# A change to a kernel

A Trainium2 kernel in Tile. Each change is traced through the code before it is run; then its result is given, and at the end why.

## The inputs

From the reference program:

~~~python
D_MODEL = 1024
BATCH = 1
SEQ = 1024
DEPTH = 1
CTX_LEN = 256
GRID_W = 64
MLA_HEADS = 8
NOPE_DIM = 64
ROPE_DIM = 32
V_DIM = 64
QK_DIM = NOPE_DIM + ROPE_DIM
Q_LORA = 256
KV_LORA = 128
MLA_WIDTH = MLA_HEADS * V_DIM
F_GROUPS = 4
F_GROUP_DIM = 128
F_WIDTH = F_GROUPS * F_GROUP_DIM
D_MIX = MLA_WIDTH + F_WIDTH
IN_SPLITS = (Q_LORA, KV_LORA, ROPE_DIM, MLA_WIDTH, F_WIDTH, F_WIDTH)
D_IN = sum(IN_SPLITS)
ROPE_BASE = 10000.0
Q_BLOCK = 128
LN_EPS = 1e-6
DEEPNORM_ALPHA = (2.0 * DEPTH) ** 0.25
DEEPNORM_BETA = (8.0 * DEPTH) ** -0.25
kernel_name = "hybrid_mla_fnet_prefix_block"
_drawn_inputs = setup_inputs
def setup_inputs(seed: int = 0) -> dict:
    key = jax.random.key(seed)
    ks = jax.random.split(key, 20)
    f32 = jnp.float32
    nrm = lambda k, shape, s: jax.random.normal(k, shape, f32) * s
    return {
        "x": nrm(ks[0], (BATCH, SEQ, D_MODEL), 1.0),
        "c": nrm(ks[1], (BATCH, D_MODEL), 1.0),
        "ctx": nrm(ks[2], (BATCH, CTX_LEN, D_MODEL), 1.0),
        "c_ctx": nrm(ks[3], (D_MODEL,), 1.0),
        "w_ada": nrm(ks[4], (DEPTH, D_MODEL, 3 * D_MODEL), 0.5 * D_MODEL ** -0.5),
        "b_ada": nrm(ks[5], (DEPTH, 3 * D_MODEL), 0.02),
        "w_in": nrm(ks[6], (DEPTH, D_MODEL, D_IN), D_MODEL ** -0.5),
        "b_in": nrm(ks[7], (DEPTH, D_IN), 0.02),
        "q_norm_g": 1.0 + nrm(ks[8], (DEPTH, Q_LORA), 0.02),
        "w_q_up": nrm(ks[9], (DEPTH, Q_LORA, MLA_HEADS * QK_DIM), Q_LORA ** -0.5),
        "kv_norm_g": 1.0 + nrm(ks[10], (DEPTH, KV_LORA), 0.02),
        "w_kv_up": nrm(ks[11], (DEPTH, KV_LORA, MLA_HEADS * (NOPE_DIM + V_DIM)), KV_LORA ** -0.5),
        "w_fourier": nrm(ks[12], (DEPTH, F_WIDTH, F_WIDTH), F_WIDTH ** -0.5),
        "b_fourier": nrm(ks[13], (DEPTH, F_WIDTH), 0.02),
        "w_out": nrm(ks[14], (DEPTH, D_MIX, D_MODEL), DEEPNORM_BETA * D_MIX ** -0.5),
        "b_out": nrm(ks[15], (DEPTH, D_MODEL), 0.02),
        "post_ln_g": 1.0 + nrm(ks[16], (DEPTH, D_MODEL), 0.02),
        "post_ln_b": nrm(ks[17], (DEPTH, D_MODEL), 0.02),
    }
def setup_inputs(seed=0):
    import zlib
    import numpy as np
    out = dict(_drawn_inputs(seed))
    spreads = {}
    factors = {'ctx': 8.0,
     'c_ctx': 8.0,
     'b_ada': 8.0,
     'b_in': 8.0,
     'q_norm_g': 8.0,
     'w_q_up': 8.0,
     'kv_norm_g': 8.0,
     'w_kv_up': 3.114,
     'b_fourier': 64.0,
     'b_out': 22.193,
     'post_ln_g': 7.963,
     'post_ln_b': 8.226}
    for name, (base, spread) in spreads.items():
        noise = np.random.default_rng([zlib.crc32(name.encode()), seed]).standard_normal(out[name].shape)
        drawn = base * np.exp(spread * noise) if base else spread * noise
        out[name] = __import__('jax').numpy.asarray(drawn.astype(out[name].dtype))
    for name, factor in factors.items():
        out[name] = (out[name] * factor).astype(out[name].dtype)
    return out
~~~

## The kernel

This version passes the check below. Parts that the changes do not touch are left out, as marked.

~~~python
import math
from contextlib import ExitStack
import numpy as np
import concourse.bass as bass
import concourse.tile as tile
from concourse import mybir
from concourse.masks import make_identity
from concourse._compat import with_exitstack
F32 = mybir.dt.float32
F32R = mybir.dt.float32r
F16 = mybir.dt.float16
I32 = mybir.dt.int32
AF = mybir.ActivationFunctionType
ALU = mybir.AluOpType
AX = mybir.AxisListType
ET = mybir.EngineType
PSUM = bass.MemoryType.PSUM
P = 128
D = 1024
T = 1024
TC = 256
HEADS = 8
QK = 96
EPS = 1e-6
ALPHA = 2.0 ** 0.25
SCALE = 1.0 / math.sqrt(QK)
NU4 = int('30')
PVT = '1' == '1'
RP = '0' == '1'
MAN = 'PVAGS'
ON_PE = set()
KCUT = ((0, 1, 2, 3), (4, 5, 6, 7), (8, 9))
SEQ = "h0' s S0b f ga S0a P0 S1a P1 S1c S0c m0 l0' gv S1b c0 x1' h1' t0 Ra m1 Rv x0 c1 t1 l1' f ga gv".split()
PVL = eval('[[0,1,2,3,4],[5,6,7,8,9]]')
TABP = eval('(("to", 0),)')
HI_CUTS = (((0, 1280, 'a'),), ((0, 1280, 'a'),))
LO_CUTS = (((0, 1280, 'p'),), ((0, 1280, 'p'),))
RBE = 'p'
GME = 'p'
SEQ2 = "h0' S0b f ga S0a E P0 S1a P1 S1c S0c m0 l0' gv S1b c0 x1' h1' t0 Ra m1 Rv x0 c1 t1 l1' f ga gv s s E s s E s s E".split()
NSEQ2 = int('30')
NLAST = int('28')
HI_LAST = HI_CUTS
LO_LAST = LO_CUTS
INSIDE = ((4, 18, 20, True), (5, 28, 31, False), (6, 29, 31, False), (7, 30, 31, False), (0, 31, 32, False), (1, 32, 32, False))
NHI = int('8')
EB = int('3')
FT = eval("{'k': [0, 0, 1], 'q': [1, 2], 'r': 4, 'p': [5, 5], 'v': [11, 14, 15, 16, 17], 'g': 29}")
ETB = int('3')
LAG = int('2')
EHB = int('3')
BP = False
BQ = {"0": False, "1": True, "v": "v"}['0']
BV = False
BACC = {'dynamic_dma_scratch_size': int('1024')}
LIFT = 15.0 * math.log(2.0)
@with_exitstack
def tile_hybrid_block(ctx: ExitStack, tc: tile.TileContext, a, out, dbg=None):
    nc = tc.nc
    const = ctx.enter_context(tc.tile_pool(name="const", bufs=1))
    big = ctx.enter_context(tc.tile_pool(name="big", bufs=NU4))
    small = ctx.enter_context(tc.tile_pool(name="small", bufs=2))
    def u4(shape, dt, name):
        return big.tile(shape, dt, tag="u4", name=name)
    def u5(shape, dt, name):
        return pools["e"].tile(shape, dt, tag="E", name=name, bufs=EB)
    pools = {}
    def tr(name):
        return pools["tr"].tile([P, 512], F32, tag="tr", name=name)
    def split(hi, lo, src, eng=None):
        nc.gpsimd.tensor_scalar(out=hi, in0=src, scalar1=1.0, scalar2=0.0, op0=ALU.mult, op1=ALU.add)
        (eng or nc.vector).tensor_tensor(out=lo, in0=src, in1=hi.bitcast(F32), op=ALU.subtract)
    rest = []
    def hi_v(hi, lo, src):
        nc.vector.tensor_scalar(out=hi, in0=src, scalar1=1.0, scalar2=0.0, op0=ALU.mult, op1=ALU.add)
        rest.append((hi, lo, src))
    def lo_v():
        hi, lo, src = rest.pop()
        nc.vector.tensor_tensor(out=lo, in0=src, in1=hi.bitcast(F32), op=ALU.subtract)
    def value(hi):
        return hi.bitcast(F32) if hi.dtype == F32R else hi
    def split_ps(hi, lo, ps, scale=None):
        if scale is None:
            nc.scalar.activation(out=hi, in_=ps, func=AF.Copy)
            nc.vector.tensor_tensor(out=lo, in0=ps, in1=value(hi), op=ALU.subtract)
        else:
            nc.scalar.activation(out=hi, in_=ps, func=AF.Copy, scale=scale)
            nc.vector.scalar_tensor_tensor(out=lo, in0=ps, scalar=scale, in1=value(hi),
                                           op0=ALU.mult, op1=ALU.subtract)
    def rsqrt(y, v, n):
        hv = small.tile([P, n], F32, tag="rs_v", name="rs_v")
        t = small.tile([P, n], F32, tag="rs_t", name="rs_t")
        nc.scalar.activation(out=t, in_=v, func=AF.Sqrt, bias=eps)
        nc.vector.tensor_scalar(out=hv, in0=v, scalar1=EPS, scalar2=-0.5, op0=ALU.add, op1=ALU.mult)
        nc.vector.reciprocal(out=y, in_=t)
        if n == 1:
            nc.vector.scalar_tensor_tensor(out=t, in0=y, scalar=hv, in1=y, op0=ALU.mult, op1=ALU.mult)
        else:
            nc.vector.tensor_tensor(out=t, in0=y, in1=y, op=ALU.mult)
            nc.vector.tensor_tensor(out=t, in0=t, in1=hv, op=ALU.mult)
        nc.vector.scalar_tensor_tensor(out=y, in0=t, scalar=1.5, in1=y, op0=ALU.add, op1=ALU.mult)
    def ln_stats(mv, xt):
        st = small.tile([P, 2, 6], F32, tag="bn", name="bn")
        for i in range(2):
            nc.vector.bn_stats(out=st[:, i, :], in_=xt[:, i * 512:(i + 1) * 512])
        nc.vector.bn_aggr(out=mv, in_=st)
    def dump(name, ap):
        if dbg is not None and name in dbg:
            nc.sync.dma_start(out=dbg[name], in_=ap)
    def mm3(ps, pairs, start=True):
        n = len(pairs)
        for i, (sh, sl, mh, ml) in enumerate(pairs):
            nc.tensor.matmul(ps, lhsT=sh, rhs=mh, start=(start and i == 0), stop=False)
            nc.tensor.matmul(ps, lhsT=sh, rhs=ml, start=False, stop=False)
            nc.tensor.matmul(ps, lhsT=sl, rhs=mh, start=False, stop=(i == n - 1))
    cols = const.tile([P, 51], F32, name="cols")
    nc.sync.dma_start(out=cols, in_=a["cols"])
    cc, bada, bfm, qg, kg, bfo = (cols[:, c0:c1] for c0, c1 in ((0, 16), (16, 32), (32, 44), (44, 46), (46, 47), (47, 51)))
    lift = const.tile([P, 1], F32, name="lift")
    nc.vector.memset(lift, LIFT)
    eps = const.tile([P, 1], F32, name="eps")
    nc.vector.memset(eps, EPS)
    ident = const.tile([P, P], F32, name="ident")
    make_identity(nc, ident)
    sel4 = const.tile([P, 4], F32, name="sel4")
    nc.vector.tensor_tensor(out=sel4[:, 0:2], in0=ident[:, 0:2], in1=ident[:, 32:34], op=ALU.add)
    nc.vector.tensor_tensor(out=sel4[:, 2:4], in0=ident[:, 64:66], in1=ident[:, 96:98], op=ALU.add)
    tr_ctx, ps_ctx, start_ctx = ExitStack(), ExitStack(), ExitStack()
    pools["tr"] = tr_ctx.enter_context(tc.tile_pool(name="ps_tr", bufs=3, space=PSUM, reuse_waits="tile"))
    pools["mm"] = ps_ctx.enter_context(tc.tile_pool(name="ps_mm", bufs=5, space=PSUM, reuse_waits="tile"))
    init = start_ctx.enter_context(tc.tile_pool(name="init", bufs=int("18"), reuse_waits="tile"))
    sc32 = init.tile([P, 8, 32], F32, tag="sc32", name="sc32", bufs=1)
    nc.vector.memset(sc32, 0.0)
    nc.scalar.activation(out=sc32[:, :, 0:2], in_=cc.rearrange("p (k t) -> p k t", t=2), func=AF.Silu)
    def i4(shape, name):
        return init.tile(shape, F32, tag="i4", name=name)
    def mm(name):
        return pools["mm"].tile([P, 512], F32, tag="mm", name=name)
    x_t = [None] * 8
    def load_x(t):
        x_t[t] = i4([P, D], f"x{t}")
        nc.sync.dma_start(out=x_t[t], in_=a["x"][t * P:(t + 1) * P, :])
    w_in = a["w_in"].rearrange("(k p) c -> p k c", p=P)
    class WBlock:
        def __init__(self, col, late=False):
            self.late, self.col, self.hi, self.lo, self.raw = late, col, [None] * 8, [None] * 8, [None] * 2
        def load(self):
            for kh in range(2):
                self.load_half(kh)
        def load_half(self, kh):
            raw = i4([P, 4, 256], f"wr{self.col}_{kh}") if self.late else u4([P, 4, 256], F32, f"wr{self.col}_{kh}")
            nc.sync.dma_start(out=raw, in_=w_in[:, 4 * kh:4 * kh + 4, self.col:self.col + 256])
            self.raw[kh] = raw
        def split(self, kh, act=False, k0=0, k1=4):
            if k0 == 0:
                self.parts = (u4([P, 4, 256], F32R, f"wh{self.col}_{kh}"),
                              u4([P, 4, 256], F32R, f"wl{self.col}_{kh}"))
            hi, lo = self.parts
            (split_ps if act else split)(hi[:, k0:k1], lo[:, k0:k1], self.raw[kh][:, k0:k1])
            for k in range(k0, k1):
                self.hi[4 * kh + k] = hi[:, k, :]
                self.lo[4 * kh + k] = lo[:, k, :]
    class WPack:
        def __init__(self, col):
            self.col, self.raw = col, {}
            self.blocks = [WBlock(col + 256 * b) for b in range(3)]
        def load(self, kh, i):
            raw = self.raw[kh, i] = u4([P, 4, 256], F32, f"wr{kh}{i}")
            for k in range(4):
                b0, b1 = max(0, 4 * i - 3 * k), min(3, 4 * i + 4 - 3 * k)
                if b0 < b1:
                    p0 = 3 * k + b0 - 4 * i
                    nc.sync.dma_start(out=raw[:, p0:p0 + b1 - b0, :].rearrange("p b c -> p (b c)"),
                                      in_=w_in[:, 4 * kh + k, self.col + 256 * b0:self.col + 256 * b1])
        def split(self, kh, i, how=None, p0=0, p1=4):
            if p0 == 0:
                self.parts = (u4([P, 4, 256], F32R, f"wh{kh}{i}"), u4([P, 4, 256], F32R, f"wl{kh}{i}"))
            hi, lo = self.parts
            (how or split)(hi[:, p0:p1], lo[:, p0:p1], self.raw[kh, i][:, p0:p1])
            for p in range(p0, p1):
                k, b = divmod(4 * i + p, 3)
                self.blocks[b].hi[4 * kh + k] = hi[:, p, :]
                self.blocks[b].lo[4 * kh + k] = lo[:, p, :]
    mod = const.tile([P, 8, 4], F32, name="mod")
    w_mod = a["w_ada"].rearrange("(k p) (s c) -> p k s c", p=P, s=3)
    GROUPS = [(i,) for i in range(8)]
    ada, ada_ps, ada_rows = {}, {}, {}
    def load_group(g):
        n = P * len(GROUPS[g])
        kk = 512 // n
        c0 = P * GROUPS[g][0]
        for k0 in range(0, 8, kk):
            w = i4([P, kk, 2, n], f"wada{g}_{k0}")
            for j in range(2):
                nc.sync.dma_start(out=w[:, :, j], in_=w_mod[:, k0:k0 + kk, j, c0:c0 + n])
            for i in range(kk):
                ada[g, k0 + i] = w[:, i]
    def ada_mms(g):
        n = P * len(GROUPS[g])
        ps = ada_ps[g] = tr(f"ada{g}")
        for c in range(4):
            for j in range(4):
                k = 2 * c + j % 2
                nc.tensor.matmul(ps[32 * j:32 * j + 32, 0:n], lhsT=sc32[:, k, :], rhs=ada[g, k][:, j // 2],
                                 start=(c == 0), stop=(c == 3), tile_position=(0, 32 * j))
        row = small.tile([P, 256], F32, tag="h", name="row", bufs=4)
        nc.scalar.activation(out=row[:, 0:n], in_=ps[:, 0:n], func=AF.Copy)
        ada_rows[g] = row
    def ada_out(g):
        row, pt, m = ada_rows[g], ada_ps[g][:, 256:264], len(GROUPS[g])
        for i in range(m):
            nc.tensor.matmul(pt[:, 4 * i:4 * i + 4], lhsT=row[:, i * P:(i + 1) * P], rhs=sel4, start=True, stop=True)
        pv = pt[:, 0:4 * m].rearrange("p (i j) -> p i j", j=4)
        d0 = GROUPS[g][0]
        dts = slice(d0, d0 + m)
        nc.vector.tensor_tensor(out=mod[:, dts, 0:2], in0=pv[:, :, 0:2],
                                in1=bada[:, d0:d0 + m].unsqueeze(2).to_broadcast([P, m, 2]), op=ALU.add)
        nc.vector.scalar_tensor_tensor(out=mod[:, dts, 2:4], in0=pv[:, :, 2:4], scalar=1.0,
                                       in1=bada[:, 8 + d0:8 + d0 + m].unsqueeze(2).to_broadcast([P, m, 2]),
                                       op0=ALU.add, op1=ALU.add)
    def norm_factors(tiles, which, mv=None):
        n = len(tiles)
        if mv is None:
            mv = small.tile([P, n, 2], F32, tag="mv", name=f"mv_{which}")
            for i, t in enumerate(tiles):
                ln_stats(mv[:, i, :], t)
        nm = small.tile([P, n], F32, tag="nm", name=f"nm_{which}")
        nc.vector.tensor_scalar_mul(nm, mv[:, :, 0], -1.0)
        rs = small.tile([P, n], F32, tag="rs", name=f"rs_{which}")
        rsqrt(rs, mv[:, :, 1], n)
        return nm, rs
    def layer_norm(tiles, which, engines=("v",)):
        layer_norm_apply(tiles, norm_factors(tiles, which), engines)
    def layer_norm_apply(tiles, factors, engines=("v",), cs=slice(0, D)):
        nm, rs = factors
        for i, t in enumerate(tiles):
            eng = {"v": nc.vector, "g": nc.gpsimd}[engines[i % len(engines)]]
            eng.tensor_scalar(out=t[:, cs], in0=t[:, cs], scalar1=nm[:, i:i + 1], scalar2=rs[:, i:i + 1],
                              op0=ALU.add, op1=ALU.mult)
    def modulate(tiles, dt, which, hi, lo):
        n = len(tiles) * P
        pt = tr(f"h{which}_{dt}")
        for i, t in enumerate(tiles):
            nc.tensor.transpose(pt[:, i * P:(i + 1) * P], t[:, dt * P:(dt + 1) * P], ident)
        h = small.tile([P, 512], F32, tag="h", name="h", bufs=4)
        nc.scalar.activation(out=h[:, :n], in_=pt[:, :n], func=AF.Identity,
                             scale=mod[:, dt, 2 + which:3 + which], bias=mod[:, dt, which:which + 1])
        split(hi, lo, h[:, :n])
    hT = {}
    GATES = [(8, 1440, 0), (8, 1440 + 256, 1), (0, 416, 0), (0, 416 + 256, 1)]
# ... lines 251 to 253 left out
    def fm_mms(ps, w, m, half, ks, parts=range(3)):
        cs = slice(m * P, (m + 1) * P)
        for k in ks:
            h = hT[k, half]
            for p in parts:
                nc.tensor.matmul(ps, lhsT=(w.hi, w.lo, w.hi)[p][k][:, cs], rhs=h[:, p // 2],
                                 start=(k == 0 and p == 0), stop=(k == 7 and p == 2))
    fps, xps, xnT = {}, {}, {}
    def x_tr(half, dt, ts=range(4)):
        if ts[0] == 0:
            xps[half, dt] = tr(f"x{half}_{dt}")
        pt = xps[half, dt]
        for t in ts:
            nc.tensor.transpose(pt[:, t * P:(t + 1) * P], x_t[4 * half + t][:, dt * P:(dt + 1) * P], ident)
    def x_out(half, dt):
        if (half, dt // 2) not in xnT:
            shape, name = [P, 2, 512], f"xnT{half}{dt // 2}"
            xnT[half, dt // 2] = i4(shape, name) if half else u4(shape, F32, name)
        nc.scalar.activation(out=xnT[half, dt // 2][:, dt % 2], in_=xps[half, dt], func=AF.Copy)
    def xT(half, dt):
        x_tr(half, dt)
        x_out(half, dt)
    def h_tile(half, dt):
        if half == 1 and dt < NHI:
            hh = hT[dt, half] = init.tile([P, 2, 512], F32R, tag="i4", name=f"h{half}{dt}")
        else:
            hh = hT[dt, half] = u4([P, 2, 512], F32R, f"h{half}{dt}")
        xt, sc, sh = xnT[half, dt // 2][:, dt % 2], mod[:, dt, 2:3], mod[:, dt, 0:1]
        h = small.tile([P, 512], F32, tag="h", name="h", bufs=4)
        nc.scalar.activation(out=hh[:, 0], in_=xt, func=AF.Identity, scale=sc, bias=sh)
        nc.gpsimd.tensor_scalar(out=h, in0=xt, scalar1=sc, scalar2=sh, op0=ALU.mult, op1=ALU.add)
        nc.vector.tensor_tensor(out=hh[:, 1], in0=h, in1=hh[:, 0].bitcast(F32), op=ALU.subtract)
    def h_first(half, dt):
        hh = hT[dt, half] = u4([P, 2, 512], F32R, f"h{half}{dt}")
        xt, sc, sh = xps[half, dt], mod[:, dt, 2:3], mod[:, dt, 0:1]
        h = small.tile([P, 512], F32, tag="h", name="h", bufs=4)
        nc.scalar.activation(out=hh[:, 0], in_=xt, func=AF.Identity, scale=sc, bias=sh)
        nc.vector.tensor_scalar(out=h, in0=xt, scalar1=sc, scalar2=sh, op0=ALU.mult, op1=ALU.add)
        nc.vector.tensor_tensor(out=hh[:, 1], in0=h, in1=hh[:, 0].bitcast(F32), op=ALU.subtract)
    def fin(half, dt, gs, parts=range(3)):
        for g in gs:
            if dt == 0 and 0 in parts:
                name = f"fin{g}_{half}"
                fps[g, half] = mm(name) if g < 5 else tr(name)
            fm_mms(fps[g, half], wf[g // 2], g % 2, half, (dt,), parts)
# ... lines 299 to 314 left out
    gpart = const.tile([P, 512], F32, name="gpart")
    w_gate = {}
    dram = ctx.enter_context(tc.tile_pool(name="dram", bufs=1, space=bass.MemoryType.DRAM))
    gsum = dram.tile([2, 512], F32, name="gsum")
    def load_gate(ks):
        for k in ks:
            w_gate[k] = i4([P, 1024], f"wgate{k}")
            nc.sync.dma_start(out=w_gate[k], in_=a["w_ada"][k * P:(k + 1) * P, 2048:3072])
    def gate_mms(cs):
        ps = tr(f"gate{cs[0]}")
        for c in cs:
            for j in range(4):
                k = 2 * c + j % 2
                nc.tensor.matmul(ps[32 * j:32 * j + 32, :], lhsT=sc32[:, k, :],
                                 rhs=w_gate[k][:, 512 * (j // 2):512 * (j // 2) + 512], start=(c == cs[0]),
                                 stop=(c == cs[-1]), tile_position=(0, 32 * j))
        nc.vector.tensor_tensor(out=gpart, in0=ps, in1=gpart, op=ALU.add)
    def gate_sums():
        t = small.tile([P, 512], F32, tag="h", name="gsum", bufs=4)
        for r in (0, 64):
            nc.sync.dma_start(out=t[r:r + 1, :], in_=gpart[r + 32:r + 33, :])
        for r in (0, 64):
            nc.vector.tensor_tensor(out=gpart[r:r + 1, :], in0=gpart[r:r + 1, :], in1=t[r:r + 1, :], op=ALU.add)
            nc.sync.dma_start(out=gsum[r // 64:r // 64 + 1, :], in_=gpart[r:r + 1, :])
    def gate_part(b, half):
        base, col, j = GATES[b]
        hs = slice(512 * half, 512 * half + 512)
        for m in range(2):
            i = 2 * j + m
            ps = mm(f"g{base}{j}{half}{m}")
            fm_mms(ps, gw[b], m, half, range(8))
            if half == 0:
                (gm if base == 0 else gf).append(u4([P, T], F32, f"gt{base}{i}"))
            dst = gm[i] if base == 0 else gf[i]
            nc.scalar.activation(out=dst[:, hs], in_=ps, func=AF.Silu, bias=bfm[:, base + i:base + i + 1])
    def warm_up(n):
        for i in range(n):
            nc.tensor.matmul(warm_ps[:, 0:P], lhsT=ident, rhs=ident, start=True, stop=True)
    warm_ps = mm("warm_up")
    with tc.manual_schedule(engines={ET.PE, ET.SP, ET.DVE, ET.Pool}):
# ... lines 355 to 365 left out
        load_gate(range(4))
        factors = norm_factors(x_t[0:4], "x0")
        layer_norm_apply(x_t[0:4], factors, ("v", "v", "g", "g"), slice(0, 512))
        warm_up(24)
# ... lines 370 to 373 left out
        x_tr(0, 0, (2, 3))
        wpack.split(0, 0, hi_v, 0, 3)
        h_first(0, 0)
        xT(0, 1)
# ... lines 378 to 380 left out
        for p in range(3):
# ... lines 382 to 384 left out
            if p == 1:
                ada_out(1)
                h_tile(0, 1)
                wpack.split(0, 0, split_ps, 3, 4)
                wpack.split(0, 1, split_ps)
        xT(0, 2)
        mv1 = small.tile([P, 4, 2], F32, tag="mv", name="mv_x1")
        for dt in range(1, 8):
            if dt < 7:
                ada_mms(dt + 1)
                fin(0, dt, (0, 1, 2))
                if dt == 6:
                    factors = norm_factors(x_t[4:8], "x1", mv1)
                ada_out(dt + 1)
                if dt == 6:
                    layer_norm_apply(x_t[4:8], factors, ("v",), slice(0, 256))
                h_tile(0, dt + 1)
                if dt + 1 < 6:
                    wpack.split((dt + 1) // 3, (dt + 1) % 3, split_ps if dt < 2 else split)
                for t in {4: (4, 5), 5: (6, 7)}.get(dt, ()):
                    ln_stats(mv1[:, t - 4, :], x_t[t])
# ... lines 406 to 417 left out
        for dt in range(7):
# ... lines 419 to 430 left out
            if dt == 5:
                gw[1].split(0)
                gw[1].split(1)
        for g in range(6):
            fin(1, 7, (g,))
            fin_out(1, g)
    wt_hi, wt_lo, wtr = [], [], []
    def load_wt():
        for k2 in range(4):
            raw = i4([P, 2, 416], f"wtr{k2}")
            nc.sync.dma_start(out=raw, in_=w_in[:, 2 * k2:2 * k2 + 2, 0:416])
            wtr.append(raw)
    for b in range(1, 4):
# ... lines 444 to 448 left out
        if b < 3:
            gw[b + 1].split(0)
            gw[b + 1].split(1)
        else:
            for k2 in range(4):
                hi = u4([P, 2, 416], F32R, f"wth{k2}")
                lo = u4([P, 2, 416], F32R, f"wtl{k2}")
                split(hi, lo, wtr[k2])
                for k in range(2):
                    wt_hi.append(hi[:, k, :])
# ... lines 459 to 471 left out
    ssq = const.tile([P, 8], F32, name="ssq")
    ssk = const.tile([P, 10], F32, name="ssk")
    rq = const.tile([P, 8], F32, name="rq")
    rk = const.tile([P, 10], F32, name="rk")
    rcos = const.tile([P, 8, 32], F32, name="rcos")
    rsin = const.tile([P, 8, 32], F32, name="rsin")
    nc.sync.dma_start(out=rcos, in_=a["rcos"])
    nc.sync.dma_start(out=rsin, in_=a["rsin"])
    def rope(dst, src, cos, sin, n, eng):
        t2 = small.tile([P, n, 32], F32, tag=f"rope{n}", name="rope", bufs=2 if n == 2 else 3)
        eng.tensor_tensor(out=dst, in0=src, in1=cos, op=ALU.mult)
        for hf in range(2):
            o, s = slice(16 * hf, 16 * hf + 16), slice(16 - 16 * hf, 32 - 16 * hf)
            eng.tensor_tensor(out=t2[:, :, o], in0=src[:, :, s], in1=sin[:, :, o], op=ALU.mult)
        nc.gpsimd.tensor_tensor(out=dst, in0=dst, in1=t2, op=ALU.add)
# ... lines 487 to 490 left out
    def token_tile(t):
# ... lines 492 to 501 left out
        sq = small.tile([P, 512], F32, tag="h", name="sq", bufs=4)
        if t < 8:
            nc.scalar.activation(out=sq[:, 0:256], in_=pt_(t)[:, 0:256], func=AF.Square, accum_out=ssq[:, t:t + 1])
        nc.scalar.activation(out=sq[:, 0:128], in_=pt_(t)[:, 256:384], func=AF.Square, accum_out=ssk[:, t:t + 1])
    def normalise(t0, t1):
        ts = slice(t0, t1)
        if t0 < 8:
            nc.vector.tensor_scalar_mul(ssq[:, ts], ssq[:, ts], 1.0 / 256)
            rsqrt(rq[:, ts], ssq[:, ts], t1 - t0)
        nc.vector.tensor_scalar_mul(ssk[:, ts], ssk[:, ts], 1.0 / 128)
        rsqrt(rk[:, ts], ssk[:, ts], t1 - t0)
        for t in range(t0, t1):
            if t < 8:
                nc.vector.tensor_scalar_mul(pt_(t)[:, 0:256], pt_(t)[:, 0:256], rq[:, t:t + 1])
            nc.vector.tensor_scalar_mul(pt_(t)[:, 256:384], pt_(t)[:, 256:384], rk[:, t:t + 1])
        for t in range(t0, t1, 2):
            src, dst = psb[t // 2][:, :, 384:416], kr[:, t:t + 2, 64:96]
            if t < 8:
# ... lines 520 to 522 left out
    def latents_t(hf):
        cs = slice(512 * hf, 512 * hf + 512)
        for kt in range(2):
            pt = tr(f"qt{kt}{hf}")
            for i in range(4):
                nc.tensor.transpose(pt[:, i * P:(i + 1) * P], pt_(4 * hf + i)[:, kt * P:(kt + 1) * P], ident)
            split_ps(qT_hi[kt][:, cs], qT_lo[kt][:, cs], pt, scale=qg[:, kt:kt + 1])
        pt = tr(f"ckt{hf}")
        for i in range(4):
            nc.tensor.transpose(pt[:, i * P:(i + 1) * P], pt_(4 * hf + i)[:, 256:384], ident)
        split_ps(ck_hi[:, cs], ck_lo[:, cs], pt, scale=kg)
# ... lines 534 to 541 left out
    for kt in range(2):
# ... lines 543 to 545 left out
        lo = u4([P, 768], F32R, f"wql{kt}")
        split(hi, lo, raw)
        wq.append((hi, lo))
    for t in range(4, 8):
# ... lines 550 to 561 left out
    dft = const.tile([P, P], F32, name="dft")
# ... lines 563 to 572 left out
    def map_weights():
        wp = u4([P, 2, 512], F32, "wp")
        wm = u4([P, 2, 512], F32, "wm")
        nc.gpsimd.tensor_tensor(out=wp, in0=wfa, in1=wfr, op=ALU.add)
        nc.gpsimd.tensor_tensor(out=wm, in0=wfa, in1=wfr, op=ALU.subtract)
        wp_hi, wp_lo = u4([P, 2, 512], F32R, "wph"), u4([P, 2, 512], F32R, "wpl")
        wm_hi, wm_lo = u4([P, 2, 512], F32R, "wmh"), u4([P, 2, 512], F32R, "wml")
        split(wp_hi, wp_lo, wp)
        split(wm_hi, wm_lo, wm)
        return wp_hi, wp_lo, wm_hi, wm_lo
    WP = int('1')
# ... lines 584 to 586 left out
    def q_mms(t, hg):
        sl = slice(t * P, (t + 1) * P)
        ps = mm(f"qup{t}{hg}")
        cs = slice(384 * hg, 384 * hg + 384)
        mm3(ps[:, 0:384], [(qT_hi[k][:, sl], qT_lo[k][:, sl], wq[k][0][:, cs], wq[k][1][:, cs])
                           for k in range(2)])
        qps[t, hg] = ps
    def q_out(t, hg):
        ps = qps[t, hg]
        pv = ps[:, 0:384].rearrange("p (h d) -> p h d", d=QK)
        nc.scalar.activation(out=q_sb[hg][:, :, t, 0:64], in_=pv[:, :, 0:64], func=AF.Copy)
        rope(q_sb[hg][:, :, t, 64:96], pv[:, :, 64:96], rcos[:, t, :].unsqueeze(1).to_broadcast([P, 4, 32]),
             rsin[:, t, :].unsqueeze(1).to_broadcast([P, 4, 32]), 4, nc.vector)
    with tc.manual_schedule(engines={ET.PE}):
# ... lines 601 to 611 left out
        pools["e"] = mid_ctx.enter_context(tc.tile_pool(name="epool", bufs=2, reuse_waits="tile"))
        qpool = mid_ctx.enter_context(tc.tile_pool(name="qpool", bufs=2, reuse_waits="tile"))
        q_sb = [qpool.tile([P, 4, 8, QK], F32, tag="q", name=f"q_sb{i}") for i in range(2)]
        def tables(nm, NK):
            tabs = []
            for ty in range(2):
                raw = u4([P, 4, NK], F32, f"{nm}r{ty}")
                nc.sync.dma_start(out=raw, in_=a[nm][ty])
                hi, lo = u4([P, 4, NK], F32R, f"{nm}h{ty}"), u4([P, 4, NK], F32R, f"{nm}l{ty}")
                for hf in range(2):
                    split(hi[:, 2 * hf:2 * hf + 2], lo[:, 2 * hf:2 * hf + 2], raw[:, 2 * hf:2 * hf + 2], nc.gpsimd if (nm, ty) in TABP else None)
                tabs.append([(hi[:, nt], lo[:, nt]) for nt in range(4)])
            return tabs
# ... lines 625 to 640 left out
    wv = u4([P, 2, 512], F32R, "wv")
    split(wk[:, 0, :], wk[:, 1, :], wkr[:, 0, :])
    def ck(i, hl):
        if i < 8:
            return (ck_hi, ck_lo)[hl][:, i * P:(i + 1) * P]
        return ckc[:, hl, (i - 8) * P:(i - 7) * P]
    late = {"on": False, "a": [], "v": []}
    def on_act(f):
        late["a"].append(f) if late["on"] else f()
    def on_dve(f):
        late["v"].append(f) if late["on"] else f()
    def evac(hi, lo, ps, pool, scale=None):
# ... lines 653 to 664 left out
        t = small.tile([P, 512], F32, tag="h", name="sp", bufs=4)
# ... lines 666 to 685 left out
    V = {}
    def build_v(grp, i2, pool):
        if grp == 0 and i2 % 2 == 0:
            V[grp, i2 // 2] = u4([P, 2, 2, 4, 2, 64], F16, f"V{grp}{i2}")
        elif i2 == 0:
            v = qpool.tile([P, 5, 2, 4, 2, 64], F16, tag="q", name="V1")
# ... lines 692 to 701 left out
    def build_qt(h, half, pool):
        pt = tr(f"qh{h}{half}")
        for i in range(4):
            nc.tensor.transpose(pt[0:QK, i * P:(i + 1) * P], q_sb[h // 4][:, h % 4, 4 * half + i, :], ident)
        QT = u4([P, 2, 512], F32R, f"QT{h}{half}")
        evac(QT[0:QK, 0, :], QT[0:QK, 1, :], pt[0:QK, :], pool, -SCALE)
        QTs[h, half] = QT
    NSET = 3
    KTh, KTl, KTc = [], [], []
    def key_rope():
        for s in range(NSET):
            KTh.append(u4([P, T], F32R, f"KTh{s}"))
            KTl.append(u4([P, T], F32R, f"KTl{s}"))
            if s == 0:
                c0 = u4([P, 2, 2, TC], F32R, "KTc0")
        KTc.extend([c0[:, 0], c0[:, 1], ckc_k1[:, 1]])
        for hf in range(3):
            n = 4 if hf < 2 else 2
# ... lines 720 to 727 left out
    def key_rope_copy(s):
        for dst, src in ((KTh[s], KTh[0]), (KTl[s], KTl[0]), (KTc[s], KTc[0])):
            nc.sync.dma_start(out=dst[64:96].bitcast(F32), in_=src[64:96].bitcast(F32))
    mixf = gf
    pqs = []
    for par in range(2):
        pq = []
        for nt in range(4):
# ... lines 736 to 741 left out
            else:
                if nt % 2 == 0:
                    t2 = pools["e"].tile([P, 2, 2, 2, 4, 64], F32R, tag="ET", name=f"pqs{par}{nt}", bufs=ETB)
# ... lines 745 to 750 left out
    nyq = pools["e"].tile([72, 2, 258], F32R, tag="EH", name="nyq", bufs=EHB)
    nc.gpsimd.memset(nyq.bitcast(F32), 0.0)
    wn = pools["e"].tile([72, 2, 512], F32R, tag="EH", name="wn", bufs=EHB)
# ... lines 754 to 756 left out
    def first_keys():
        key_rope()
        for c in range(3):
            build_kt(0, c, False)
        build_qt(0, 0, False)
    KR = int("0")
    for par, NK in enumerate((258, 256)):
# ... lines 764 to 770 left out
        if par == 0:
            AT, BT = (u5([P, 2, 2, NK], F32R, f"{ab}T0") for ab in "AB")
        else:
            both = pools["e"].tile([P, 2, 2, 2, NK], F32R, tag="ET", name="ABT1", bufs=ETB)
            AT, BT = both[:, 0], both[:, 1]
        NT_ = nyq[:, par]
# ... lines 777 to 794 left out
        if par == 0:
            wsq = small.tile([P, 512], F32R, tag="h", name="wsq", bufs=4)
            nc.scalar.activation(out=wsq, in_=wkr[:, 1, :], func=AF.Square, scale=kg)
            ones = small.tile([P, P], F32R, tag="h", name="ones", bufs=4)
# ... lines 799 to 802 left out
            vscale = const.tile([P, 2, 4], F32, name="vscale")
# ... lines 804 to 808 left out
        if par == 1:
            vrow = mm("vrow")
            dg = small.tile([P, 512], F32R, tag="h", name="dg", bufs=4)
# ... lines 812 to 814 left out
            nc.vector.tensor_tensor(out=wkr[:, 1, :], in0=wkr[:, 1, :], in1=vrow, op=ALU.mult)
            split(wv[:, 0, :], wv[:, 1, :], wkr[:, 1, :])
    def fourier_out(par, m, alloc):
        AT, BT, NT_ = four[par]
        NK = (258, 256)[par]
# ... lines 820 to 826 left out
        ta = small.tile([P, 512], F32, tag="h", name="ta", bufs=4)
# ... lines 828 to 833 left out
        for ks, r0, r1, op in outs:
            tf = small.tile([P, 512], F32, tag="h", name="tf", bufs=4)
# ... lines 836 to 846 left out
    pools["tr"] = at_ctx.enter_context(tc.tile_pool(name="ps_tr2", bufs=3, space=PSUM, reuse_waits="tile"))
    ps_s = at_ctx.enter_context(tc.tile_pool(name="ps_s", bufs=1, space=PSUM, reuse_waits="tile"))
    SL = [ps_s.tile([P, 1024], F32, tag=f"SL{j}", name=f"SL{j}") for j in range(2)]
    SC = ps_s.tile([P, 512], F32, tag="SC", name="SC")
    class Pair:
        def __init__(self, n):
            self.n, self.h, self.pr = n, n // 4, n % 4
            self.grp, self.e = self.h // 4, self.h % 2
            self.E, self.EH, self.ET = [None, None], [None, None], None
            self.mx = None
            self.po = None
            self.pt = {}
        def q(self, j):
            QT = QTs[self.h, self.pr // 2]
            qs = slice(((2 * self.pr + j) % 4) * P, ((2 * self.pr + j) % 4) * P + P)
            return QT[0:QK, 0, qs], QT[0:QK, 1, qs]
        def s_lat(self, j, c):
            s = self.h % NSET
            if c < 2:
                cs = slice(512 * c, 512 * c + 512)
                k, to = (KTh[s][0:QK, cs], KTl[s][0:QK, cs]), SL[j][:, cs]
            else:
                k, to = (KTc[s][0:QK, 0, :], KTc[s][0:QK, 1, :]), SC[:, 256 * j:256 * j + 256]
            mm3(to, [(*self.q(j), *k)])
        def minimum(self, j, src, dst, c):
            nc.vector.tensor_scalar(out=dst, in0=src, scalar1=0.0, scalar2=3e38, op0=ALU.add, op1=ALU.min,
                                    accum_out=self.mx[:, c:c + 1])
        def max_lat(self, j):
            if j == 0:
                self.mx = small.tile([P, 6], F32, tag="mx", name="mx")
            self.E[j] = u5([P, 1280], F32, "E")
            self.minimum(j, SL[j], self.E[j][:, 0:1024], 2 + j)
        def max_ctx(self, j):
            self.minimum(j, SC[:, 256 * j:256 * j + 256], self.E[j][:, 1024:1280], 4 + j)
        def bias(self, j):
            nc.vector.tensor_scalar(out=self.mx[:, j:j + 1], in0=self.mx[:, 2 + j:3 + j], scalar1=self.mx[:, 4 + j:5 + j],
                                    scalar2=LIFT, op0=ALU.min, op1=ALU.add)
        def exp(self, j):
            qt = 2 * self.pr + j
            nc.scalar.activation(out=self.E[j], in_=self.E[j], func=AF.Exp, scale=-1.0, bias=self.mx[:, j:j + 1],
                                 accum_out=sums[self.h][:, qt:qt + 1])
        def hi(self, j):
            self.EH[j] = pools["e"].tile([P, 2, 1280], F16, tag="EH", name="EH", bufs=EHB)
            for c0, c1, eng in (HI_LAST if self.n >= NLAST else HI_CUTS)[j]:
                o, i = self.EH[j][:, 0, c0:c1], self.E[j][:, c0:c1]
                if eng == "a":
                    nc.scalar.activation(out=o, in_=i, func=AF.Copy)
                else:
                    {"v": nc.vector, "p": nc.gpsimd}[eng].tensor_scalar(out=o, in0=i, scalar1=1.0, scalar2=0.0,
                                                                        op0=ALU.mult, op1=ALU.add)
        def lo(self, j):
            for c0, c1, eng in (LO_LAST if self.n >= NLAST else LO_CUTS)[j]:
                cs = slice(c0, c1)
                {"v": nc.vector, "p": nc.gpsimd}[eng].tensor_tensor(
                    out=self.EH[j][:, 1, cs], in0=self.E[j][:, cs], in1=self.EH[j][:, 0, cs], op=ALU.subtract)
            self.weights_t()
            nc.sync.dma_start(out=self.ET[:, j], in_=self.EH[j].rearrange("p l k -> p (l k)"), transpose=True)
        def weights_t(self):
            if self.ET is None:
                self.ET = pools["e"].tile([P, 2, 20, P], F16, tag="ET", name="ET", bufs=ETB)
        def on_pe(self, j):
            return (self.n, j) in ON_PE
        def e_tr(self, j, c):
            self.weights_t()
            kts = KCUT[c]
            pt = self.pt[j, c] = tr("et")
            for i, kt in enumerate(kts):
                nc.tensor.transpose(pt[:, i * P:(i + 1) * P], self.E[j][:, kt * P:(kt + 1) * P], ident)
        def e_out(self, j, c, what="av"):
            k0, n = KCUT[c][0], len(KCUT[c])
            pt = self.pt[j, c][:, 0:n * P].rearrange("p (k q) -> p k q", q=P)
            hi, lo = self.ET[:, j, k0:k0 + n], self.ET[:, j, 10 + k0:10 + k0 + n]
            if "a" in what:
                nc.scalar.activation(out=hi, in_=pt, func=AF.Copy)
            if "v" in what:
                nc.vector.tensor_tensor(out=lo, in0=pt, in1=hi, op=ALU.subtract)
# ... lines 923 to 938 left out
        def pv_top(self):
            mine, other = self.rows()
            self.pvt = small.tile([P, 512], F32, tag="h", name="pvt", bufs=4)
            nc.scalar.activation(out=self.pvt[mine, 0:256], in_=self.po[other, 0:256], func=AF.Copy)
            if RP:
                nc.scalar.activation(out=self.pvt[mine, 256:512], in_=self.po[mine, 0:256], func=AF.Copy)
        def rows(self):
            e = self.e
            return slice(64 * e, 64 * e + 64), slice(64 - 64 * e, 128 - 64 * e)
        def pv_out(self):
            mine, other = self.rows()
            (nc.gpsimd if RP else nc.vector).tensor_tensor(
                out=ats[self.h // 2][mine, 256 * self.pr:256 * self.pr + 256],
                in0=self.pvt[mine, 256:512] if RP else self.po[mine, 0:256], in1=self.pvt[mine, 0:256], op=ALU.add)
    ats, sums, rinv, rbs = {}, {}, {}, {}
    def sum_rows(h):
        rinv[h] = small.tile([P, 8], F32, tag="ri", name="ri", bufs=3)
        nc.vector.reciprocal(out=rinv[h], in_=sums[h])
    def finish_rows(pair, half):
        rb = small.tile([P, 4, 2, 64], F32, tag="h", name="rb", bufs=4)
        for e in range(2):
            o, i = rb[:, :, e, :], rinv[2 * pair + e][:, 4 * half:4 * half + 4].unsqueeze(2).to_broadcast([P, 4, 64])
            if RBE == "a":
                nc.scalar.activation(out=o, in_=i, func=AF.Copy)
            else:
                nc.gpsimd.tensor_scalar(out=o, in0=i, scalar1=1.0, scalar2=0.0, op0=ALU.mult, op1=ALU.add)
        rbs[pair, half] = rb
    def finish_pair(pair, half):
        hs = slice(512 * half, 512 * half + 512)
        rb = rbs[pair, half]
        pt = tr(f"r{pair}{half}")
        for i in range(4):
            nc.tensor.transpose(pt[:, i * P:(i + 1) * P], rb[:, i].rearrange("p a b -> p (a b)"), ident)
        def out():
            nc.vector.scalar_tensor_tensor(out=gm[pair][:, hs], in0=pt, scalar=vscale[:, 0, pair:pair + 1],
                                           in1=gm[pair][:, hs], op0=ALU.mult, op1=ALU.mult)
            {'v': nc.vector, 'p': nc.gpsimd}[GME].tensor_tensor(out=gm[pair][:, hs], in0=ats[pair][:, hs], in1=gm[pair][:, hs], op=ALU.mult)
        on_dve(out)
    ORDER = [4, 5, 6, 7, 0, 1, 2, 3]
    wo, mix, gate = {}, {}, []
    def gate_rows():
        g = u4([P, D], F32, "gate")
        for j in range(2):
            nc.sync.dma_start(out=g[:, 512 * j:512 * j + 512], in_=gsum[j:j + 1, :].to_broadcast([P, 512]))
        gate.append(g)
    raws = {}
    def load_wo(kt, alloc=None):
        raws[kt] = alloc(f"wor{kt}") if alloc else u4([P, D], F32, f"wor{kt}")
        nc.sync.dma_start(out=raws[kt], in_=a["w_out"][kt * P:(kt + 1) * P, :])
    def prep(kt, n=1, part=None, how=None):
        part = part or (lambda name: u4([P, D], F32R, name))
        src = mixf[kt - 4] if kt >= 4 else gm[kt]
        cs = [slice(D // n * i, D // n * (i + 1)) for i in range(n)]
        def parts(to, name, c, x):
            if kt not in to:
                to[kt] = (part(f"{name}h{kt}"), part(f"{name}l{kt}"))
            (how or split_ps)(to[kt][0][:, c], to[kt][1][:, c], x[:, c])
        return ([lambda c=c: parts(wo, "wo", c, raws[kt]) for c in cs]
                + [lambda c=c: parts(mix, "m", c, src) for c in cs])
    def split_p(hi, lo, src):
        split(hi, lo, src, nc.gpsimd)
    HALVES = ((0, 512), (512, 1024))
    def out_mms(ps, t, i, cuts=HALVES):
        sl = slice(t * P, (t + 1) * P)
        kt = ORDER[i]
        mh, ml = mix[kt][0][:, sl], mix[kt][1][:, sl]
        wh, wl = wo[kt]
        for st, w in ((mh, wh), (mh, wl), (ml, wh)):
            for c in cuts:
                nc.tensor.matmul(ps[c], lhsT=st, rhs=w[:, c[0]:c[1]], start=(i == 0 and st is mh and w is wh),
                                 stop=(i == 7 and st is ml))
    def po_t(t):
        if t % 4 < 2:
            return {c: SL[t % 4][:, c[0]:c[1]] for c in HALVES}
        if t % 4 == 2:
            return {c: tr(f"o{t}{c[0]}") for c in HALVES}
        return {HALVES[0]: SC, HALVES[1]: tr(f"o{t}")}
    NP = 4 * HEADS
    fills = {n: [] for n in range(NP + LAG)}
    fills[0] = [lambda: build_qt(0, 1, False)] + [lambda i2=i2: build_v(0, i2, False) for i2 in range(3, 5)]
    for h in range(HEADS - 1):
# ... lines 1020 to 1022 left out
        for hf in range(2):
            fills[4 * h + FT['q'][hf]].append(lambda hf=hf, h1=h + 1: build_qt(h1, hf, BQ))
        if h % 2:
            p = h // 2
# ... lines 1027 to 1033 left out
    def start_head(h):
        if h % 2 == 0:
            ats[h // 2] = u4([P, T], F32, f"at{h}")
        sums[h] = small.tile([P, 8], F32, tag="sums", name="sums")
    steps, pss = [], {}
    early = [(t, i) for i in range(4) for t in range(2)]
    done = set()
    start_head(0)
    key_rope_copy(1)
    key_rope_copy(2)
    warm = small.tile([P, 1], F32, tag="warm", name="warm")
    nc.scalar.activation(out=warm, in_=ta[:, 0:1], func=AF.Exp, scale=0.0)
    p0 = pairs[0]
    with tc.manual_schedule(engines={ET.PE}):
        VA, VB = eval('(1,3)')
# ... lines 1049 to 1053 left out
        for i2 in range(VA, VB):
            build_v(0, i2, False)
        if "m0'" not in SEQ:
            p0.max_lat(0)
        if "c0'" not in SEQ:
            p0.max_ctx(0)
        if "t0'" not in SEQ:
            p0.bias(0)
        if "x0'" not in SEQ:
            p0.exp(0)
        if "h0'" not in SEQ and not p0.on_pe(0):
            p0.hi(0)
        if "l0'" not in SEQ and not p0.on_pe(0):
            p0.lo(0)
        p0.s_lat(1, 0)
        p0.s_lat(1, 1)
        p0.s_lat(1, 2)
        for i2 in range(VB, 3):
            build_v(0, i2, False)
        if "m1'" not in SEQ:
            p0.max_lat(1)
        if "c1'" not in SEQ:
            p0.max_ctx(1)
        if "t1'" not in SEQ:
            p0.bias(1)
        if "x1'" not in SEQ:
            p0.exp(1)
        if "h1'" not in SEQ:
            p0.hi(1)
        if "l1'" not in SEQ:
            p0.lo(1)
        for m in range(2, 4):
# ... lines 1086 to 1088 left out
    with tc.manual_schedule(engines={{'P': ET.PE, 'V': ET.DVE, 'A': ET.Activation, 'G': ET.Pool, 'S': ET.SP}[c] for c in MAN}):
        for n in range(NP + LAG):
# ... lines 1091 to 1098 left out
            for kt, _, r, beside in INSIDE:
                if n == r:
                    steps += prep(kt, 2, how=split_p) if beside else prep(kt)
            for op in (SEQ2 if n >= NSEQ2 else SEQ):
                k = int(op[1]) if len(op) > 1 and op[1].isdigit() else 0
                who, c = nxt, op[0]
# ... lines 1105 to 1122 left out
                elif c == "x":
                    who.exp(k)
                elif op == "ga" or op == "gv":
                    for ab in ("a" if op == "ga" else "av"):
                        for f in late[ab]:
                            f()
# ... lines 1129 to 1140 left out
                elif c == "R":
                    who.pv_out() if op == "Rv" else who.pv_top()
                elif c == "f":
                    if fill:
# ... lines 1145 to 1176 left out
    tail = ctx.enter_context(tc.tile_pool(name="tail", bufs=8, reuse_waits="tile"))
    def tl(name):
        return tail.tile([P, D], F32, tag="tl", name=name)
    def tw(name):
        return tail.tile([P, D], F32R, tag="tw", name=name)
# ... lines 1182 to 1192 left out
    def finish(t, ps):
# ... lines 1194 to 1197 left out
        st = small.tile([P, 3, 6], F32, tag="bnf", name="bnf")
        for j, c in enumerate(ps):
            cs = slice(*c)
            y = small.tile([P, 512], F32, tag="h", name="y", bufs=4)[:, 0:c[1] - c[0]]
# ... lines 1202 to 1204 left out
        mv = small.tile([P, 2], F32, tag="mvf", name="mvf")
        nc.vector.bn_aggr(out=mv, in_=st[:, 0:len(ps), :])
        rs = small.tile([P, 1], F32, tag="rsf", name="rsf")
        if t == 7:
            nm = small.tile([P, 1], F32, tag="nmf", name="nmf")
# ... lines 1210 to 1255 left out
    def tab(k):
        ang = 2 * np.pi * ((n[:, None] * k[None, :]) % 1024) / 1024
        t = np.stack([np.cos(ang), np.sin(ang)])
        return np.ascontiguousarray(t.reshape(2, 4, 128, -1).transpose(0, 2, 1, 3)).astype(np.float32)
# ... lines 1260 to 1292 left out
def kernel(**inputs):
# ... lines 1294 to 1298 left out
    for name, v in arrays.items():
        feed[f"in_{name}_dram"] = v
        aps[name] = nc.dram_tensor(f"in_{name}_dram", v.shape, mybir.dt.from_np(v.dtype), kind="ExternalInput").ap()
    out = nc.dram_tensor("out_0_dram", (1024, 1024), F32, kind="ExternalOutput").ap()
# ... lines 1303 to 1307 left out
~~~

## The check

Each version is built for the chip and then run in the instruction-level simulator with its race detector on. The run must end, and the outputs must be finite and agree with the reference within bounds. A version can fail by a data race, a semaphore race, a deadlock, NaN or inf, wrong values, a read of memory that it has not written, or a refusal by the build. The simulator fills memory that was never written with NaN and refuses most reads of bytes that still belong to an earlier tile. Tile gives a tile its slot at its first write; tiles of one tag take their slots in the order in which the code first writes them, while other ready work may be reordered; a deadlock over slots is found when the kernel is built.

## Change 1, to the kernel above

~~~diff
--- before.py
+++ after.py
@@ -28,16 +28,16 @@
 PVT = '1' == '1'
 RP = '0' == '1'
 MAN = 'PVAGS'
-ON_PE = set()
+ON_PE = {(n, 1) for n in range(19, 30, 2)}
 KCUT = ((0, 1, 2, 3), (4, 5, 6, 7), (8, 9))
-SEQ = "h0' s S0b f ga S0a P0 S1a P1 S1c S0c m0 l0' gv S1b c0 x1' h1' t0 Ra m1 Rv x0 c1 t1 l1' f ga gv".split()
+SEQ = "h0' s S0b f ga S0a P0 S1a P1 S1c S0c m0 l0' gv S1b T1a' T1b' T1c' c0 x1' h1' t0 U1a' Ra m1 Rv U1b' U1c' x0 c1 t1 l1' f ga gv".split()
 PVL = eval('[[0,1,2,3,4],[5,6,7,8,9]]')
 TABP = eval('(("to", 0),)')
 HI_CUTS = (((0, 1280, 'a'),), ((0, 1280, 'a'),))
 LO_CUTS = (((0, 1280, 'p'),), ((0, 1280, 'p'),))
 RBE = 'p'
 GME = 'p'
-SEQ2 = "h0' S0b f ga S0a E P0 S1a P1 S1c S0c m0 l0' gv S1b c0 x1' h1' t0 Ra m1 Rv x0 c1 t1 l1' f ga gv s s E s s E s s E".split()
+SEQ2 = "h0' S0b f ga S0a E P0 S1a P1 S1c S0c m0 l0' gv S1b T1a' T1b' T1c' c0 x1' h1' t0 U1a' Ra m1 Rv U1b' U1c' x0 c1 t1 l1' f ga gv s s E s s E s s E".split()
 NSEQ2 = int('30')
 NLAST = int('28')
 HI_LAST = HI_CUTS
~~~

### Trace

1. The diff, in order.
   - `ON_PE` goes from empty to (19,1), (21,1), (23,1), (25,1), (27,1), (29,1): query half 1 of six pairs in heads 4 to 7.
   - `SEQ` gains `T1a' T1b' T1c'` after `S1b`, `U1a'` after `t0`, and `U1b' U1c'` after `Rv`. By their names these reach `e_tr` and `e_out`, which touch E[1], `tr` PSUM tiles and ET.
   - `SEQ2` gains the same tokens. It runs for n >= 30.

2. Dispatch. The lines handling T, U and the prime mark are left out (1105-1122, 1129-1140). The printed parts include `who, c = nxt, op[0]`, `elif c == "x": who.exp(k)`, and the prologue. The prologue runs `p0.exp(0)` because `x0'` is not in `SEQ`, and leaves `exp(1)` to the loop because `x1'` is there. So a primed token acts on the pair whose scores were made one trip earlier, and `x1'` is that pair's first exp of E[1]. T1 and U1 carry the same mark and are read as the same pair.

3. Operands. `nc.tensor.transpose(pt[...], self.E[j][...], ident)` takes fp32 from SBUF into PSUM, at most four 128-column blocks in one 2 KiB bank. `KCUT` of 4, 4 and 2 blocks covers 10 blocks, or 1280 columns. `e_out` writes ET slots k0.. and 10+k0.. as F16 in SBUF, from ScalarE and then VectorE with one PSUM input. Both forms are legal. `weights_t` allocates ET only if it is None, so half 0's DMA transpose and half 1's copies share one tile in disjoint halves.

4. What does `T1a'` read? For pair 19, `m1` and `c1` of the preceding trip fill E[1] with negated scores through `minimum`. In the next trip the code order is `S1b T1a' T1b' T1c' c0 x1'`. `exp` works in place: `out=self.E[j], in_=self.E[j]`. The transposes therefore come before the exp in program order, and dependencies follow program order: they read raw scores, and `x1'` must wait for all three reads (write after read). Values alone would already be wrong, though finite, if the trip could finish.

5. Can the three transposes get slots? Attention-phase PSUM holds `ps_tr2` with 3 bufs of one bank, `SL0` and `SL1` of [P,1024] F32 at two banks each, and `SC` at one bank. That is 3 + 4 + 1 = 8, all of PSUM. The PV lines that allocate `po` are left out (923-938). However, `s_lat` fills both 512-column parts of each SL and both 256-column halves of SC, so the only PSUM left for a separate `po` is `tr`.

6. Lifetime of `po`. `P0` and `P1` write it before `T1a'`. It is read by `pv_top` at `Ra` (ScalarE) and by `pv_out` at `Rv` (VectorE, `in0=... self.po[mine, 0:256]`, which also needs `pvt` from `Ra`). Both tokens stand after `x1'`. The fill tile of the first `f` is evacuated by `ga` and `gv`, ahead of the T tokens.

7. Slots by hand for pair 19: po holds one, T1a the second, T1b the third. T1c needs a release.
   - T1a is released after `U1a'`, whose first step is `nc.scalar.activation(out=hi, in_=pt, ...)`, followed by the VectorE subtraction.
   - T1b is released after `U1b'`, later still.
   - po is released after `Rv`, which needs `Ra` on ScalarE.

8. Does ScalarE reach any of these? `MAN = 'PVAGS'` puts ScalarE under manual schedule, so code order stands, and the Trainium skill (PSUM page) calls its queue strict FIFO. Its order here is `x1'`, then `U1a'`, `Ra`, `U1b'`. From step 4, `x1'` waits for T1c to read E[1]. T1c waits for a slot that only `U1a'`, `U1b'` or `Ra` with `Rv` leads to freeing, and all of those follow `x1'`. The ring closes: T1c → slot → `U1a'` or `Ra` → `x1'` → T1c.

9. Could another order break the ring? `x1'` must wait for T1c, and with ScalarE in `MAN` `Ra`, which `Rv` needs, stays behind `x1'`, so T1c cannot slip behind `Rv`, nor can ScalarE hoist `U1a'`. Which slot is chosen makes no difference, since all three have their release behind `x1'`.

10. Remaining places. `SEQ2` trips start at n = 30. The last `ON_PE` pair is 29, so the tokens there should be skipped if the hidden handlers test `on_pe`. EH and the DMA transpose lose one user in six pairs, which adds no space. ET and E keep their sizes.

11. Weighing. The slot ring is met first, when the build orders the first `ON_PE` pair, and holds on every schedule given the printed engine order. The raw-score read of step 4 would give wrong values only if `po` sat elsewhere. A pass would require the hidden dispatch to bind T to a pair whose exp has already run, which the shared prime mark speaks against. The forecast is a deadlock over `tr` slots.

Verdict before the run: it deadlocks (chance of passing: 8 in 100).

### Result

The version deadlocked.

~~~text
DeadlockException: Deadlock detected!
Tile et_4250 (needed by I-4251, InstMatmult from kernel.py::914) is waiting for a slot of tag 'tr' of pool 'ps_tr2' (bufs=3); all of that tag's slots are held by et_4240, et_4245, pv_4201.
If the tiles on a line above must be live at the same time, raise bufs= for their tag or give some of them another tag.
  line 1303, in kernel: with tile.TileContext(nc, schedule_with_timeline_sim=True) as tc:
~~~

## Trying a fix

Steps 4 and 7 to 9 found this ring. In the message, `et_4240` and `et_4245` are T1a and T1b, `pv_4201` is `po`, and `et_4250` is T1c, refused a fourth `tr` slot with `bufs=3`. Transposes must follow `x1'`, and T1c must also follow `U1a'`.

~~~diff
--- before.py
+++ after.py
@@ -31,5 +31,5 @@
 ON_PE = {(n, 1) for n in range(19, 30, 2)}
 KCUT = ((0, 1, 2, 3), (4, 5, 6, 7), (8, 9))
-SEQ = "h0' s S0b f ga S0a P0 S1a P1 S1c S0c m0 l0' gv S1b T1a' T1b' T1c' c0 x1' h1' t0 U1a' Ra m1 Rv U1b' U1c' x0 c1 t1 l1' f ga gv".split()
+SEQ = "h0' s S0b f ga S0a P0 S1a P1 S1c S0c m0 l0' gv S1b c0 x1' T1a' T1b' h1' t0 U1a' T1c' Ra m1 Rv U1b' U1c' x0 c1 t1 l1' f ga gv".split()
 PVL = eval('[[0,1,2,3,4],[5,6,7,8,9]]')
 TABP = eval('(("to", 0),)')
@@ -38,5 +38,5 @@
 RBE = 'p'
 GME = 'p'
-SEQ2 = "h0' S0b f ga S0a E P0 S1a P1 S1c S0c m0 l0' gv S1b T1a' T1b' T1c' c0 x1' h1' t0 U1a' Ra m1 Rv U1b' U1c' x0 c1 t1 l1' f ga gv s s E s s E s s E".split()
+SEQ2 = "h0' S0b f ga S0a E P0 S1a P1 S1c S0c m0 l0' gv S1b c0 x1' T1a' T1b' h1' t0 U1a' T1c' Ra m1 Rv U1b' U1c' x0 c1 t1 l1' f ga gv s s E s s E s s E".split()
 NSEQ2 = int('30')
 NLAST = int('28')
~~~

`x1'` no longer waits for a transpose, and the transposes read exponentials. At most three `tr` tiles live at once: `po`, T1a and T1b, then T1c in the slot that `U1a'` frees. E and ET counts stay at three. The risk lies in the left-out handlers: the binding of T and U, and whether `h1'` and `l1'` skip pairs in `ON_PE`. Passing looks likely. Chance of passing: 86 in 100.

The patched version passed the check.

The run confirms that the patched order builds and gives right values; it was not run on a chip. The patch cures the fault and keeps every `ON_PE` pair. The try's "T1c must also follow `U1a'`" is too strong: once `x1'` precedes the T tokens, `U1a'` needs, of the three transposes, T1a alone and would free its slot, so that move is likely not needed. The `SEQ2` hunk was not tested alone.

## Why change 1 failed

A wait for a slot is harmless only if some release can come without the waiting instruction. Here each release must follow a ScalarE instruction (`U1a'`, `U1b'` or `Ra`) that is coded behind an in-place write, `exp` on `self.E[j]`, and that write must wait for the reads coded before it. With `ON_PE` empty, no `e_tr` ran: neither the reads before `x1'` nor the extra `tr` tiles existed.

The order of the T tokens and `x1'` carries a second rule: a transpose coded before an in-place exp takes the raw scores. The patched order meets both.

On a chip. The build stops while the instructions are being ordered, so no program exists and nothing reaches a chip.

The trace in hindsight. The forecast was right. Step 8 decided it, closing the ring from `T1c'` through `x1'` to the slot releases; step 7 had named the three holders. Step 2 guessed the pair behind the primed tokens from unprinted dispatch lines. Step 5 inferred from eight full banks that `po` is a `tr` tile, its allocation being left out, and `pv_4201` among the holders in `ps_tr2` bears that out. Step 10's skipping of tokens in `SEQ2` also rests on hidden handlers. The second fault, raw scores read before `exp` in step 4, was never reached by a run; the patched version lacks it, since `x1'` precedes all T tokens.

To carry over. When tokens that take slots are added to a manually ordered schedule, count the live tiles of the tag at each one, and check whether anything that a slot's release must follow waits on the instruction that wants the slot; an in-place write coded between a new read and the release is one such case.
